# Filler matmuls between the mixing-phase TensorE steps to hold the PE clock up

A Trainium2 kernel in raw Bass, reviewed for correctness before it was run.

## The reference

~~~python
import jax, jax.numpy as jnp
from jax import lax
import numpy as np
D_MODEL = 1024
BATCH = 1
SEQ = 256
DEPTH = 1
PLE_DIM = 256
HEAD_DIM = 64
FOX_HEADS = 8
RWKV_HEADS = 8
FOX_WIDTH = FOX_HEADS * HEAD_DIM
RWKV_WIDTH = RWKV_HEADS * HEAD_DIM
MIX_WIDTH = FOX_WIDTH + RWKV_WIDTH
Q_BLOCK = 128
DECAY_LORA = 64
ICLR_LORA = 64
GATE_LORA = 128
FOX_IN = 4 * FOX_WIDTH + FOX_HEADS
RWKV_IN = 3 * RWKV_WIDTH + DECAY_LORA + ICLR_LORA + GATE_LORA
IN_WIDTH = FOX_IN + RWKV_IN
FOX_SPLIT_IDX = (FOX_WIDTH, 2 * FOX_WIDTH, 3 * FOX_WIDTH, 4 * FOX_WIDTH)
RWKV_SPLIT_IDX = (RWKV_WIDTH, 2 * RWKV_WIDTH, 3 * RWKV_WIDTH,
                  3 * RWKV_WIDTH + DECAY_LORA, 3 * RWKV_WIDTH + DECAY_LORA + ICLR_LORA)
N_EXPERTS = 32
TOP_K = 4
EXPERT_FF = 1024
SWIGLU_LIMIT = 7.0
SWIGLU_ALPHA = 1.702
MOE_BLOCK = 256
NORM_EPS = 1e-6
GN_EPS = 64e-5
kernel_name = "fox_rwkv7_hybrid_moe_ple_block"
def rmsnorm(x, g):
    xf = x.astype(jnp.float32)
    y = xf * lax.rsqrt(jnp.mean(xf * xf, axis=-1, keepdims=True) + NORM_EPS)
    return (y * g.astype(jnp.float32)).astype(x.dtype)
def token_shift(z):
    return jnp.pad(z[:, :-1], ((0, 0), (1, 0), (0, 0)))
def fox_attention(q, k, v, log_f):
    B, S, H, Dh = q.shape
    nblk = S // Q_BLOCK
    c = jnp.cumsum(log_f, axis=1)
    c_keys = c.transpose(0, 2, 1)
    qb = q.reshape(B, nblk, Q_BLOCK, H, Dh).transpose(1, 0, 2, 3, 4)
    cb = c.reshape(B, nblk, Q_BLOCK, H).transpose(1, 0, 3, 2)
    kpos = jnp.arange(S)
    scale = HEAD_DIM ** -0.5
    def block(args):
        i, q_i, c_i = args
        s = jnp.einsum('bqhd,bkhd->bhqk', q_i, k, preferred_element_type=jnp.float32) * scale
        s = s + (c_i[..., :, None] - c_keys[..., None, :])
        qpos = i * Q_BLOCK + jnp.arange(Q_BLOCK)
        s = jnp.where(kpos[None, :] <= qpos[:, None], s, -jnp.inf)
        pr = jax.nn.softmax(s, axis=-1)
        return jnp.einsum('bhqk,bkhd->bqhd', pr.astype(v.dtype), v)
    out = lax.map(block, (jnp.arange(nblk), qb, cb))
    return out.transpose(1, 0, 2, 3, 4).reshape(B, S, H, Dh)
def rwkv7_recurrence(r, w, k, v, a, b):
    B, S, H, N = r.shape
    def step(state, inp):
        r_t, w_t, k_t, v_t, a_t, b_t = inp
        sa = jnp.einsum('bhvk,bhk->bhv', state, a_t)
        state = (state * w_t[:, :, None, :] + sa[..., None] * b_t[:, :, None, :]
                 + v_t[..., None] * k_t[:, :, None, :])
        return state, jnp.einsum('bhvk,bhk->bhv', state, r_t)
    xs = tuple(t.transpose(1, 0, 2, 3) for t in (r, w, k, v, a, b))
    _, y = lax.scan(step, jnp.zeros((B, H, N, N), jnp.float32), xs)
    return y.transpose(1, 0, 2, 3)
def rwkv7_time_mix(z_all, mu, w0, w2, a0, a2, g2, k_k, k_a, r_k, ln_w, ln_b):
    B, S, _ = z_all.shape
    f32 = jnp.float32
    z = (z_all + (token_shift(z_all) - z_all) * mu).astype(f32)
    r, k, v, zw, za, zg = jnp.split(z, RWKV_SPLIT_IDX, axis=-1)
    w_log = -jax.nn.softplus(-(w0.astype(f32) + jnp.tanh(zw) @ w2.astype(f32))) - 0.5
    decay = jnp.exp(-jnp.exp(w_log))
    a = jax.nn.sigmoid(a0.astype(f32) + za @ a2.astype(f32))
    g = jax.nn.sigmoid(zg) @ g2.astype(f32)
    heads = lambda t: t.reshape(B, S, RWKV_HEADS, HEAD_DIM)
    kk = heads(k * k_k.astype(f32))
    kk = kk / jnp.maximum(jnp.sqrt(jnp.sum(kk * kk, axis=-1, keepdims=True)), 1e-12)
    k = k * (1.0 + (a - 1.0) * k_a.astype(f32))
    rh, kh, vh, ah = heads(r), heads(k), heads(v), heads(a)
    y = rwkv7_recurrence(rh, heads(decay), kh, vh, -kk, kk * ah)
    mean = jnp.mean(y, axis=-1, keepdims=True)
    var = jnp.mean(jnp.square(y - mean), axis=-1, keepdims=True)
    y = ((y - mean) * lax.rsqrt(var + GN_EPS)).reshape(B, S, RWKV_WIDTH)
    y = y * ln_w.astype(f32) + ln_b.astype(f32)
    bonus = jnp.sum(rh * kh * r_k.astype(f32), axis=-1, keepdims=True) * vh
    y = (y + bonus.reshape(B, S, RWKV_WIDTH)) * g
    return y.astype(z_all.dtype)
def moe_ffn(h, w_router, b_router, w_gu, b_gu, w_down, b_down):
    B, S, D = h.shape
    xt = h.reshape(-1, D)
    N = xt.shape[0]
    NK = N * TOP_K
    logits = (xt @ w_router).astype(jnp.float32) + b_router.astype(jnp.float32)
    top_val, top_idx = lax.top_k(logits, TOP_K)
    gates = jax.nn.softmax(top_val, axis=-1)
    flat_e = top_idx.reshape(-1)
    flat_tok = jnp.arange(NK) // TOP_K
    order = jnp.argsort(flat_e)
    e_sorted, tok_sorted, g_sorted = flat_e[order], flat_tok[order], gates.reshape(-1)[order]
    counts = jnp.bincount(flat_e, length=N_EXPERTS)
    group_start = jnp.cumsum(counts) - counts
    padded = ((counts + MOE_BLOCK - 1) // MOE_BLOCK) * MOE_BLOCK
    pad_end = jnp.cumsum(padded)
    pad_start = pad_end - padded
    dest = pad_start[e_sorted] + (jnp.arange(NK) - group_start[e_sorted])
    n_blocks = -(-NK // MOE_BLOCK) + N_EXPERTS
    P = n_blocks * MOE_BLOCK
    pad_tok = jnp.full((P,), N, jnp.int32).at[dest].set(tok_sorted.astype(jnp.int32))
    pad_gate = jnp.zeros((P,), jnp.float32).at[dest].set(g_sorted)
    block_e = jnp.clip(jnp.searchsorted(pad_end, jnp.arange(n_blocks) * MOE_BLOCK, side='right'),
                       0, N_EXPERTS - 1)
    def expert_block(args):
        idx, gt, e = args
        xb = jnp.take(xt, idx, axis=0, mode='fill', fill_value=0)
        hh = (xb @ w_gu[e] + b_gu[e]).astype(jnp.float32)
        glu = jnp.minimum(hh[:, :EXPERT_FF], SWIGLU_LIMIT)
        lin = jnp.clip(hh[:, EXPERT_FF:], -SWIGLU_LIMIT, SWIGLU_LIMIT)
        act = (glu * jax.nn.sigmoid(SWIGLU_ALPHA * glu) * (lin + 1.0)).astype(xt.dtype)
        return (act @ w_down[e] + b_down[e]).astype(jnp.float32) * gt[:, None]
    y_pad = lax.map(expert_block, (pad_tok.reshape(n_blocks, MOE_BLOCK),
                                   pad_gate.reshape(n_blocks, MOE_BLOCK), block_e))
    out = jnp.zeros((N, D), jnp.float32).at[pad_tok].add(y_pad.reshape(P, D), mode='drop')
    return out.astype(h.dtype).reshape(B, S, D)
def setup_inputs(seed: int = 0) -> dict:
    key = jax.random.key(seed)
    ks = iter(jax.random.split(key, 40))
    L = DEPTH
    f32 = jnp.float32
    def nrm(shape, scale):
        return jax.random.normal(next(ks), shape, f32) * scale
    def gain(shape):
        return 1.0 + nrm(shape, 0.05)
    def unif(shape, lo, hi):
        return jax.random.uniform(next(ks), shape, f32, minval=lo, maxval=hi)
    return {
        "x": nrm((BATCH, SEQ, D_MODEL), 1.0),
        "p": nrm((DEPTH, BATCH, SEQ, PLE_DIM), 1.0),
        "mix_norm": gain((L, D_MODEL)),
        "w_in": nrm((L, D_MODEL, IN_WIDTH), D_MODEL ** -0.5),
        "fox_f_bias": unif((L, FOX_HEADS), 1.0, 5.0),
        "fox_q_norm": gain((L, HEAD_DIM)),
        "fox_k_norm": gain((L, HEAD_DIM)),
        "rwkv_mu": unif((L, RWKV_IN), 0.0, 1.0),
        "rwkv_w0": unif((L, RWKV_WIDTH), -6.5, -1.5),
        "rwkv_w2": nrm((L, DECAY_LORA, RWKV_WIDTH), 0.1),
        "rwkv_a0": nrm((L, RWKV_WIDTH), 0.1),
        "rwkv_a2": nrm((L, ICLR_LORA, RWKV_WIDTH), 0.1),
        "rwkv_g2": nrm((L, GATE_LORA, RWKV_WIDTH), GATE_LORA ** -0.5),
        "rwkv_k_k": 0.85 + nrm((L, RWKV_WIDTH), 0.02),
        "rwkv_k_a": 1.0 + nrm((L, RWKV_WIDTH), 0.02),
        "rwkv_r_k": nrm((L, RWKV_HEADS, HEAD_DIM), 0.1),
        "rwkv_ln_w": gain((L, RWKV_WIDTH)),
        "rwkv_ln_b": nrm((L, RWKV_WIDTH), 0.01),
        "w_out": nrm((L, MIX_WIDTH, D_MODEL), MIX_WIDTH ** -0.5),
        "moe_norm": gain((L, D_MODEL)),
        "w_router": nrm((L, D_MODEL, N_EXPERTS), D_MODEL ** -0.5),
        "b_router": nrm((L, N_EXPERTS), 0.01),
        "w_gu": nrm((L, N_EXPERTS, D_MODEL, 2 * EXPERT_FF), D_MODEL ** -0.5),
        "b_gu": nrm((L, N_EXPERTS, 2 * EXPERT_FF), 0.01),
        "w_down": nrm((L, N_EXPERTS, EXPERT_FF, D_MODEL), EXPERT_FF ** -0.5),
        "b_down": nrm((L, N_EXPERTS, D_MODEL), 0.01),
        "ple_norm": gain((L, D_MODEL)),
        "w_ple_gate": nrm((L, D_MODEL, D_MODEL), D_MODEL ** -0.5),
        "w_ple_proj": nrm((L, PLE_DIM, D_MODEL), PLE_DIM ** -0.5),
        "final_norm": gain((D_MODEL,)),
    }
def reference(x, p, mix_norm, w_in, fox_f_bias, fox_q_norm, fox_k_norm, rwkv_mu, rwkv_w0, rwkv_w2,
              rwkv_a0, rwkv_a2, rwkv_g2, rwkv_k_k, rwkv_k_a, rwkv_r_k, rwkv_ln_w, rwkv_ln_b, w_out,
              moe_norm, w_router, b_router, w_gu, b_gu, w_down, b_down, ple_norm, w_ple_gate,
              w_ple_proj, final_norm):
    B, S, _ = x.shape
    for i in range(DEPTH):
        h = rmsnorm(x, mix_norm[i])
        z = h @ w_in[i]
        z_fox, z_rwkv = z[..., :FOX_IN], z[..., FOX_IN:]
        fq, fk, fv, fog, ff = jnp.split(z_fox, FOX_SPLIT_IDX, axis=-1)
        hd = lambda t: t.reshape(B, S, FOX_HEADS, HEAD_DIM)
        q = rmsnorm(hd(fq), fox_q_norm[i])
        k = rmsnorm(hd(fk), fox_k_norm[i])
        log_f = jax.nn.log_sigmoid(ff.astype(jnp.float32) + fox_f_bias[i].astype(jnp.float32))
        fox_out = fox_attention(q, k, hd(fv), log_f).reshape(B, S, FOX_WIDTH) * jax.nn.sigmoid(fog)
        rwkv_out = rwkv7_time_mix(z_rwkv, rwkv_mu[i], rwkv_w0[i], rwkv_w2[i], rwkv_a0[i], rwkv_a2[i],
                                  rwkv_g2[i], rwkv_k_k[i], rwkv_k_a[i], rwkv_r_k[i],
                                  rwkv_ln_w[i], rwkv_ln_b[i])
        x = x + jnp.concatenate([fox_out, rwkv_out], axis=-1) @ w_out[i]
        x = x + moe_ffn(rmsnorm(x, moe_norm[i]), w_router[i], b_router[i], w_gu[i], b_gu[i],
                        w_down[i], b_down[i])
        gate = jax.nn.sigmoid(rmsnorm(x, ple_norm[i]) @ w_ple_gate[i])
        x = x + gate * (p[i] @ w_ple_proj[i])
    return rmsnorm(x, final_norm)
_drawn_inputs = setup_inputs
def setup_inputs(seed=0):
    import zlib
    import numpy as np
    out = dict(_drawn_inputs(seed))
    spreads = {}
    factors = {'fox_q_norm': 3.666,
     'fox_k_norm': 3.784,
     'rwkv_k_k': 2.892,
     'rwkv_ln_b': 4.426,
     'b_gu': 8.0,
     'b_down': 8.0,
     'ple_norm': 6.95}
    for name, (base, spread) in spreads.items():
        noise = np.random.default_rng([zlib.crc32(name.encode()), seed]).standard_normal(out[name].shape)
        drawn = base * np.exp(spread * noise) if base else spread * noise
        out[name] = __import__('jax').numpy.asarray(drawn.astype(out[name].dtype))
    for name, factor in factors.items():
        out[name] = (out[name] * factor).astype(out[name].dtype)
    return out
~~~

## The kernel before

This version passed the check below.

Parts that the change does not touch are left out, as marked.

~~~python
from contextlib import ExitStack
import concourse.bass as bass
from concourse import mybir
F32 = mybir.dt.float32
F16 = mybir.dt.float16
I32 = mybir.dt.int32
ALU = mybir.AluOpType
ACT = mybir.ActivationFunctionType
AX = mybir.AxisListType
P = 128
D = 1024
SEQ = 256
TB = SEQ // P
KD = D // P
PLE = 256
HD = 64
NHEAD = 8
NJ = NHEAD * HD // P
CH = 64
NC = SEQ // CH
NE = 32
TOPK = 4
FF = 1024
KF = FF // P
LIMIT = 7.0
SALPHA = 1.702
EPS = 1e-6
GN_EPS = 64e-5
DECAY = 0.6065306597126334
SLOTS = 64
NCH = SEQ // SLOTS
NITEM = NE + SEQ * TOPK // SLOTS
IW = NITEM + 1
NSLOT = 6
NRAW = 3
WSCALE = 64.0
MARKS = 3
PW = 512
FAR = 1000.0
FOXW, RW0 = NHEAD * HD, 4 * NHEAD * HD + NHEAD
ZP = [(RW0 + 3 * FOXW, 256), (RW0 + FOXW, PW), (RW0, PW), (RW0 + 2 * FOXW, PW),
      (0, PW), (FOXW, PW), (3 * FOXW, PW), (2 * FOXW, PW)]
NPRE = len(ZP) + 2
Z_PIECE = [0] * 2 + [1] * 4 + [2] * 4 + [3] * 4 + [4] * 4 + [5] * 4 + [6] * 4
NZ = len(Z_PIECE)
N_SHIFT = 14
Z_DONE = [2, 6, 10, 14, 18, 22, 26, NZ + 3]
def layout(spec):
    at, out = 0, {}
    for name, n in spec:
        out[name] = (at, at + n)
        at += n
    return out, at
CONST, NCONST = layout([("ident", P), ("blk", P), ("inclT", CH), ("strictT", CH), ("m0", CH)]
                       + [(f"m{k}T", CH) for k in range(6)]
                       + [("eye", CH), ("causal", 3 * P), ("reset", SEQ), ("tri", P), ("ones", SEQ),
                          ("iota_s", 2 * SLOTS), ("delta", NHEAD), ("iota_i", IW), ("thr", 1), ("eval", 1),
                          ("far", P)])
PARAM, NPARAM = layout([("mix", KD), ("ple", KD), ("mu", N_SHIFT), ("w0", NJ), ("a0", NJ), ("k_k", NJ),
                        ("k_a", NJ), ("r_k", NJ), ("ln_w", NJ), ("ln_b", NJ), ("qn", 1), ("kn", 1), ("fb", 1)])
LEVELS = range(1, 6)
_heads = iter([("sc", 0), ("sc", 1)]
              + [x for h in range(NHEAD) for x in [("pt", h), ("o", h)] + [("sc", h + 2)] * (h + 2 < NHEAD)])
def take(n):
    return [x for _, x in zip(range(n), _heads)]
MIX_ORDER = [("vp", 0), ("z", 18), ("bp", 0), ("z", 19), ("kp", 0), ("z", 20), ("ma", 0), ("z", 21), ("mk", 0),
             ("z", 22), ("aa", 0), ("z", 23), ("q", 1), ("z", 24), ("t", 1), ("tt", 1), ("q", 2), ("z", 25),
             ("z", 26), ("t", 2), ("tt", 2), ("q", 3), ("z", 27), ("t", 3), ("tt", 3), ("z", 28), ("q", 4),
             ("qss", 0), ("t", 4), ("kss", 0), ("tt", 4), ("q", 5)]
MIX_ORDER += take(1) + [("tt", 5)] + take(1)
for _c in range(NC):
    MIX_ORDER += [("x", _c)] + take(1) + [("u", _c)] + take(1) + [("d", _c)] + take(1 + _c % 2) + [("y", _c)] + take(2)
MIX_ORDER += take(99)
PE_STEPS = ([f"hT{k}" for k in range(KD)] + ["z0", "z1"] + [f"z{n}" for n in range(2, 6)] + ["uwua"]
            + [f"z{n}" for n in range(6, 10)] + ["g", "ssk"] + [f"z{n}" for n in range(10, 18)] + ["bn"])
PE_STEPS += [f"{kind}{n}" for kind, n in MIX_ORDER]
PE_STEPS += ["mean", "var", "xo0", "xo1", "xo2", "xo3"] + [f"h2T{k}" for k in range(KD)]
PE_STEPS += ["logits", "rank", "rrT", "grT", "count", "pos", "ri", "gi", "ei"]
ON_VECTOR = {"ma": ["at"], "mk": ["mk"], "aa": ["aa", "mq1"], "z": [], "vp": [], "bp": [], "kp": [],
             "qss": ["qn", "ksqf"], "kss": ["kn", "ck0", "ck1"], "x": [], "y": []}
ON_SCALAR = {"vp": ["vp"], "bp": ["bp"], "kp": ["kp"], "qss": ["qrs"], "kss": ["krs"]}
mixv, mixa = [], []
for kind, n in MIX_ORDER:
    mixv += ON_VECTOR.get(kind, [])
    mixa += ON_SCALAR.get(kind, [])
    if kind == "z":
        mixa += [f"z{n}"]
        mixv += ["ffabs"] * (n == NZ) + ["fc", "qsq"] * (n == NZ + 2)
        mixa += ["ffe", "ffl"] * (n == NZ)
    elif kind == "q":
        mixv += [f"mq{n + 1}"] * (n < 5)
        mixa += [f"q{n}"]
    elif kind in ("t", "tt"):
        mixv += [f"{kind}{n}"]
    elif kind == "sc":
        mixv += [f"mx{n}"] + [f"ck{n + 2}"] * (n + 2 < NHEAD)
        mixa += [f"p{n}"]
    elif kind == "pt":
        mixv += [f"pr{n}"]
        mixa += [f"pt{n}"]
    elif kind == "o":
        mixv += [f"o{n}"] * (n % 2)
    elif kind == "u":
        mixv += [f"u{n}"]
    elif kind == "d":
        mixv += [f"s{n}"]
    elif kind in ("x", "y"):
        mixa += [f"{kind}{n}"]
DVE_STEPS = (["init", "rstd0", "hn0", "rstd1", "hn1"] + [f"hT{k}" for k in range(0, KD, 2)]
             + [f"sh{n}" for n in range(6)] + ["ksq", "scan"] + [f"sh{n}" for n in range(6, 10)] + ["kmax", "kk", "bprod"]
             + [f"sh{n}" for n in range(10, 14)] + ["tildes"]
             + mixv + ["cent", "vsq", "mix"] + [f"xo{g}" for g in range(4)]
             + ["rs2", "h2"] + [f"h2T{k}" for k in range(0, KD, 2)]
             + ["lg", "sel", "gr", "rr", "rrT", "valid", "oh", "tabs"])
ACT_STEPS = (["ssq0", "sd0", "ssq1", "sd1"] + [f"hT{k}" for k in range(1, KD, 2)]
             + [f"z{n}" for n in range(6)] + ["lz", "swaa"] + [f"z{n}" for n in range(6, 10)] + ["nk", "exps", "g"]
             + [f"z{n}" for n in range(10, 18)] + mixa
             + ["gsd", "ssq2", "sd2"] + [f"h2T{k}" for k in range(1, KD, 2)] + ["hh", "lex", "grT"])
def fox_rwkv7_moe_ple(nc, t, out):
    with ExitStack() as ctx:
        def sb(name, shape, dt=F32):
            return ctx.enter_context(nc.sbuf_tensor(name, shape, dt))
        def sem(name):
            return ctx.enter_context(nc.semaphore(name))
        PS = ctx.enter_context(nc.psum_tensor("PS", [P, 8, 512], F32))
        PSF = PS[:, :, :].rearrange("p b n -> p (b n)")
        ring = sb("ring", [P, NSLOT, KD * PW])
        con = sb("con", [P, NCONST])
        prm = sb("prm", [P, NPARAM])
        xq = sb("xq", [P, TB * D])
        hT = sb("hT", [P, KD, SEQ])
        B = sb("B", [P, 15, D])
        FG = sb("FG", [P, NJ, SEQ])
        FV = sb("FV", [P, TB, FOXW])
        rz = sb("rz", [P, 4, SEQ + 4])
        LZ = sb("LZ", [P, 2, SEQ])
        lora = sb("lora", [P, 2 * FOXW])
        wff = sb("wff", [P, KD, NHEAD])
        wr = sb("wr", [P, KD, NE])
        brt = sb("brt", [P, NE])
        S = sb("S", [P, 2, NJ * HD])
        XU = sb("XU", [P, 2, NJ * HD])
        WC = sb("WC", [P, NJ * NC])
        col = sb("col", [P, 32])
        epsc = sb("epsc", [P, 4])
        EI = sb("EI", [1, 64], I32)
        RI = sb("RI", [P, IW, TB])
        GI = sb("GI", [P, IW, TB])
        bcur = sb("bcur", [P, 16])
        bT = FG[:, :, :].rearrange("p a b -> p (a b)")[:, 0:NE * 16].rearrange("p (e n) -> p e n", n=16)
        def c_(name):
            return con[:, CONST[name][0]:CONST[name][1]]
        def p_(name, i=0):
            a = PARAM[name][0] + i
            return prm[:, a:a + 1]
        def b4(i):
            return B[:, i, :].rearrange("p (j t) -> p j t", j=NJ)
        def b16(i):
            return B[:, i, :].rearrange("p (g c) -> p g c", g=NJ * NC)
# ... lines 160 to 166 left out
        QT = xq[:, 0:D].rearrange("p (j t) -> p j t", j=NJ)
        KT = xq[:, D:2 * D].rearrange("p (j t) -> p j t", j=NJ)
        hn = B[:, 0:2, :]
        AR = B[:, 10:12, :].rearrange("p a n -> p (a n)").rearrange("p (g s c) -> p g s c", g=16, s=2)
# ... lines 171 to 185 left out
        fv2 = FV[:, :, :].rearrange("p a b -> p (a b)")
        def half(ap):
            return ap.bitcast(F16)
        HH = half(B[:, 12, :]).rearrange("p (b d) -> p b d", b=TB)
        HL = half(B[:, 13, :]).rearrange("p (b d) -> p b d", b=TB)
        xh, xl, ah, al = (half(fv2[:, a:a + 256]) for a in (0, 256, 512, 768))
        PM = half(rzf[:, 0:TB * SLOTS // 2]).rearrange("p (b t) -> p b t", b=TB)
        PG = rzf[:, 128:128 + 2 * TB * SLOTS].rearrange("p (b t) -> p b t", b=TB)
# ... lines 194 to 198 left out
        R = fv2[:, 0:24 * NE].rearrange("p (s e) -> p s e", e=NE)
        RRT, GRT = lora[:, 0:SEQ], lora[:, SEQ:2 * SEQ]
        SEL4 = lora[:, 2 * SEQ:3 * SEQ].rearrange("p (b n) -> p b n", b=TB)
        OH = lora[:, 768:768 + IW]
        TOP = lora[:, 832:848].rearrange("p (b n) -> p b n", b=TB)
        GTEQ = LZ[:, 0, 0:192]
# ... lines 205 to 240 left out
        TPE_STEPS = ["pp", "t0", "t1"] + [f"gate{g}" for g in range(4)]
        TDVE_STEPS = ["x30", "x31", "hT0", "hT1", "rstd"]
        TACT_STEPS = ["hT0", "ssq0", "hT1", "ssq1", "sd"]
# ... lines 244 to 257 left out
        def _(sp):
# ... lines 259 to 275 left out
            for q, before in ((0, 25), (1, NZ + 2), (2, 9)):
                sp.wait_ge(s_pe, pe_at[f"z{before}"])
                sp.dma_start(ring[:, q, :], t["we"][0, q]).then_inc(s_slot[q], 16)
            sp.wait_ge(s_pe, pe_at[f"sc{NHEAD - 1}"])
            sp.dma_start(xq[:, :], t["x"]).then_inc(s_x2, 16)
            sp.wait_ge(s_dve, dve_at[f"o{NHEAD - 1}"])
# ... lines 282 to 314 left out
        def _(pe):
            def fin(mm, name):
                finish(mm, "pe", name)
            ident = c_("ident")
            blk = c_("blk")
            pe.wait_ge(s_in, 32)
            for b in range(TB):
                pe.wait_ge(s_dve, dve_at[f"hn{b}"])
                for k in range(KD):
                    mm = pe.transpose(PS[:, k, b * P:(b + 1) * P], hn[:, b, k * P:(k + 1) * P], ident)
                    if b == TB - 1:
                        fin(mm, f"hT{k}")
# ... lines 327 to 338 left out
                w = ring[:, piece % NSLOT, 0:KD * width].rearrange("p (k c) -> p k c", k=KD)
                at = (n - Z_PIECE.index(piece)) * P if n < NZ else 0
                for k in range(KD):
                    flags = dict(start=(k == 0), stop=(k == KD - 1))
                    if n < NZ:
                        mm = pe.matmul(bank(n % 4, SEQ), w[:, k, at:at + P], hT[:, k, :], **flags)
                    elif n == NZ:
                        mm = pe.matmul(PS[0:NHEAD, n % 4, 0:SEQ], wff[:, k, :], hT[:, k, :], **flags)
                    else:
                        b = n - NZ - 1
                        mm = pe.matmul(bank(n % 4), hT[:, k, b * P:(b + 1) * P], w[:, k, :], **flags)
                fin(mm, f"z{n}")
            def sums(b0, src, name):
                for j in range(NJ):
                    mm = pe.matmul(PS[:, b0 + j // 2, (j % 2) * SEQ:(j % 2 + 1) * SEQ], blk, src[:, j, :],
                                   start=True, stop=True)
                fin(mm, name)
            for n in range(6):
                z(n)
            pe.wait_ge(s_act, act_at["lz"])
            pe.wait_ge(s_aux, 64)
            for j in range(NJ):
                cols = slice((j % 2) * SEQ, (j % 2 + 1) * SEQ)
                pe.matmul(PS[:, 4 + j // 2, cols], lora[0:64, j * P:(j + 1) * P], LZ[0:64, 0, :], start=True, stop=True)
                mm = pe.matmul(PS[:, 6 + j // 2, cols], lora[64:P, j * P:(j + 1) * P], LZ[64:P, 0, :],
                               start=True, stop=True)
            fin(mm, "uwua")
            for n in range(6, 10):
                z(n)
            pe.wait_ge(s_act, act_at["swaa"])
            for j in range(NJ):
                mm = pe.matmul(PS[:, 4 + j // 2, (j % 2) * SEQ:(j % 2 + 1) * SEQ],
                               lora[:, FOXW + j * P:FOXW + (j + 1) * P], LZ[:, 1, :], start=True, stop=True)
            fin(mm, "g")
            pe.wait_ge(s_dve, dve_at["ksq"])
            sums(6, b4(7), "ssk")
            for n in range(10, 18):
                z(n)
            pe.wait_ge(s_dve, dve_at["bprod"])
            pe.wait_ge(s_act, act_at["nk"])
            sums(6, b4(7), "bn")
            def per_head(b0, lhs, rhs, n=CH):
                for g in range(16):
                    for h2 in range(2):
                        rows = slice(64 * h2, 64 * h2 + 64)
                        f = PSF[rows, b0 * 512 + g * n:b0 * 512 + (g + 1) * n]
                        mm = pe.matmul(f, lhs(rows, g), rhs(rows, g), start=True, stop=True)
                return mm
            def eye(rows, g):
                return con[rows, CONST["ident"][0] + rows.start:CONST["ident"][0] + rows.stop]
            def blocks(i):
                return lambda rows, g: b16(i)[rows, g, :]
            pe.wait_ge(s_dve, dve_at["tildes"])
            pe.wait_ge(s_act, act_at["g"])
            def ar(rows, g):
                return AR[rows, g, :, :].rearrange("p s c -> p (s c)")
            def matrices(kind):
                if kind == "vp":
                    fin(per_head(4, blocks(2), eye), "vp0")
                elif kind == "bp":
                    fin(per_head(6, blocks(4), eye), "bp0")
                elif kind == "kp":
                    pe.wait_ge(s_act, act_at["vp"])
                    fin(per_head(4, blocks(1), eye), "kp0")
                elif kind == "ma":
                    pe.wait_ge(s_act, act_at["kp"])
                    fin(per_head(4, blocks(4), ar, 2 * CH), "ma0")
                elif kind == "mk":
                    pe.wait_ge(s_dve, dve_at["at"])
                    fin(per_head(4, blocks(1), ar, 2 * CH), "mk0")
                elif kind == "aa":
                    pe.wait_ge(s_dve, dve_at["mk"])
                    fin(per_head(4, lambda rows, g: AR[rows, g, 0, :], blocks(4)), "aa0")
                elif kind == "qss":
                    pe.wait_ge(s_dve, dve_at["qsq"])
                    pe.wait_ge(s_act, act_at[f"z{NZ + 2}"])
                    sums(0, rzf.rearrange("p (j t) -> p j t", j=NJ), "qss0")
                elif kind == "kss":
                    pe.wait_ge(s_dve, dve_at["ksqf"])
                    sums(2, rzf.rearrange("p (j t) -> p j t", j=NJ), "kss0")
            def level(kind, k):
                if kind == "q":
                    pe.wait_ge(s_dve, dve_at[f"tt{k - 1}" if k > 1 else "mq1"])
                    fin(per_head(4, blocks(1), blocks(8)), f"q{k}")
                elif kind == "t":
                    pe.wait_ge(s_act, act_at[f"q{k}"])
                    fin(per_head(6, blocks(14), blocks(4)), f"t{k}")
                else:
                    pe.wait_ge(s_act, act_at[f"q{k}"])
                    fin(per_head(4, blocks(4), blocks(14)), f"tt{k}")
            def head(kind, h):
                j, rows = h // 2, slice(64 * (h % 2), 64 * (h % 2) + 64)
                dec = slice(rows.start, rows.start + 40)
                if kind == "sc":
                    pe.wait_ge(s_dve, dve_at[f"ck{h}"])
                    for b in range(TB):
                        o = PS[:, h % 2, b * P:(2 * b + 1) * P]
                        n = (b + 1) * P
                        pe.matmul(o, QT[rows, j, b * P:(b + 1) * P], KT[rows, j, 0:n], start=True, stop=False)
                        mm = pe.matmul(o, CQ[dec, b * P:(b + 1) * P], CKh[dec, 0:n], start=False, stop=True)
                elif kind == "pt":
                    pe.wait_ge(s_dve, dve_at[f"pr{h}"])
                    for i in range(3):
                        mm = pe.transpose(PS[:, 2, i * P:(i + 1) * P], att[:, h % 2, i * P:(i + 1) * P], ident)
                else:
                    pe.wait_ge(s_act, act_at[f"pt{h}"])
                    if h % 2 == 0 and h >= 2:
                        pe.wait_ge(s_dve, dve_at[f"o{h - 1}"])
                    v = slice(h * HD, (h + 1) * HD)
                    pe.matmul(PS[rows, 3, 0:P], FV[:, 0, v], lzf[:, 0:P], start=True, stop=True)
                    pe.matmul(PS[rows, 3, P:2 * P], FV[:, 0, v], lzf[:, P:2 * P], start=True, stop=False)
                    mm = pe.matmul(PS[rows, 3, P:2 * P], FV[:, 1, v], lzf[:, 2 * P:3 * P], start=False, stop=True)
                fin(mm, f"{kind}{h}")
            def state(kind, c):
                def both(b0, pairs):
                    for j in range(NJ):
                        g = j * NC + c
                        for h2 in range(2):
                            rows = slice(64 * h2, 64 * h2 + 64)
                            for i, (lhs, rhs) in enumerate(pairs):
                                mm = pe.matmul(PS[rows, b0, j * 64:(j + 1) * 64], lhs(rows, g, j), rhs(rows, g, j),
                                               start=(i == 0), stop=(i == len(pairs) - 1))
                    return mm
                def blk_(i):
                    return lambda rows, g, j: b16(i)[rows, g, :]
                def of(x, s):
                    return lambda rows, g, j: x[rows, s, j * 64:(j + 1) * 64]
                def ar_(s):
                    return lambda rows, g, j: AR[rows, g, s, :]
                if kind == "x":
                    if c == 0:
                        pe.wait_ge(s_dve, dve_at["tt5"])
                    else:
                        pe.wait_ge(s_dve, dve_at[f"s{c - 1}"])
                    mm = both(4, [(ar_(0), of(S, c % 2)), (blk_(2), blk_(3))])
                elif kind == "u":
                    pe.wait_ge(s_act, act_at[f"x{c}"])
                    mm = both(5, [(blk_(14), of(XU, 0))])
                elif kind == "d":
                    pe.wait_ge(s_dve, dve_at[f"u{c}"])
                    mm = both(7, [(blk_(6), of(XU, 1)), (blk_(7), blk_(3))])
                else:
                    if c:
                        pe.wait_ge(s_act, act_at[f"y{c - 1}"])
                    mm = both(6, [(of(S, c % 2), ar_(1)), (of(XU, 1), blk_(12)), (blk_(3), blk_(13))])
                fin(mm, f"{kind}{c}")
            for kind, n in MIX_ORDER:
                if kind == "z":
                    z(n)
                elif kind in ("q", "t", "tt"):
                    level(kind, n)
                elif kind in ("sc", "pt", "o"):
                    head(kind, n)
                elif kind in ("x", "u", "d", "y"):
                    state(kind, n)
                else:
                    matrices(kind)
            def w_out(g, first):
                q, b = g // 2, g % 2
                w = ring[:, 4 + q, :].rearrange("p (k c) -> p k c", k=KD)
                for k in range(NJ) if first else range(NJ, KD):
                    mm = pe.matmul(bank(g), mixT[:, k, b * P:(b + 1) * P], w[:, k, :],
                                   start=(k == 0), stop=(k == KD - 1))
                return mm
            pe.wait_ge(s_act, act_at[f"y{NC - 1}"])
            sums(4, b4(8), "mean")
            pe.wait_ge(s_dve, dve_at[f"o{NHEAD - 1}"])
            pe.wait_ge(s_slot[4], 32)
            w_out(0, True)
            pe.wait_ge(s_dve, dve_at["vsq"])
            sums(6, b4(1), "var")
            w_out(1, True)
            pe.wait_ge(s_slot[5], 32)
            w_out(2, True)
            w_out(3, True)
            pe.wait_ge(s_dve, dve_at["mix"])
            for g in range(4):
                fin(w_out(g, False), f"xo{g}")
            pe.wait_ge(s_dve, dve_at["h2"])
            for k in range(KD):
                if k >= 4:
                    if k % 2:
                        pe.wait_ge(s_act, act_at[f"h2T{k - 4}"])
                    else:
                        pe.wait_ge(s_dve, dve_at[f"h2T{k - 4}"])
                for b in range(TB):
                    mm = pe.transpose(PS[:, 4 + k % 4, b * P:(b + 1) * P], H2[:, b, k * P:(k + 1) * P], ident)
                fin(mm, f"h2T{k}")
            pe.wait_ge(s_act, act_at[f"h2T{KD - 1}"])
            pe.wait_ge(s_dve, dve_at[f"h2T{KD - 2}"])
            for b in range(TB):
                for k in range(KD):
                    mm = pe.matmul(PS[:, 0, b * NE:(b + 1) * NE], h2T[:, k, b * P:(b + 1) * P], wr[:, k, :],
                                   start=(k == 0), stop=(k == KD - 1))
            fin(mm, "logits")
            pe.wait_ge(s_dve, dve_at["sel"])
            pe.matmul(PS[:, 1, 0:NE], c_("tri"), R[:, 2, :], start=True, stop=True)
            pe.matmul(PS[:, 1, NE:2 * NE], c_("tri"), R[:, 3, :], start=True, stop=False)
            fin(pe.matmul(PS[:, 1, NE:2 * NE], c_("ones")[:, 0:P], R[:, 2, :], start=False, stop=True), "rank")
            def rows4(i):
                return R[:, i:i + 4, :].rearrange("p a b -> p (a b)")
            pe.wait_ge(s_dve, dve_at["rr"])
            for b in range(TB):
                mm = pe.transpose(PS[:, 2, b * P:(b + 1) * P], rows4(4 + 4 * b), ident)
            fin(mm, "rrT")
            for b in range(TB):
                mm = pe.transpose(PS[:, 3, b * P:(b + 1) * P], rows4(12 + 4 * b), ident)
            fin(mm, "grT")
            for b in range(TB):
                mm = pe.matmul(PS[:, 4, 0:1], SEL4[:, b, :], c_("ones")[:, 0:1], start=(b == 0), stop=(b == 1))
            fin(mm, "count")
            pe.wait_ge(s_dve, dve_at["valid"])
            fin(pe.matmul(PS[:, 5, 0:1], c_("tri"), col[:, 20:21], start=True, stop=True), "pos")
            pe.wait_ge(s_dve, dve_at["oh"])
            pe.wait_ge(s_act, act_at["grT"])
            for b in range(TB):
                mm = pe.matmul(PS[:, 6, b * 64:b * 64 + IW], RRT[:, b * P:(b + 1) * P], OH, start=True, stop=True)
            fin(mm, "ri")
            for b in range(TB):
                mm = pe.matmul(PS[:, 7, b * 64:b * 64 + IW], GRT[:, b * P:(b + 1) * P], OH, start=True, stop=True)
            fin(mm, "gi")
            pe.matmul(PS[0:1, 1, 0:IW], c_("eval"), OH, start=True, stop=True)
            fin(pe.matmul(PS[0:1, 1, NITEM + 1:NITEM + 2], col[:, 20:21], c_("ones")[:, 0:1], start=True, stop=True), "ei")
            pe.wait_ge(s_dve, dve_at["tabs"])
            pe.wait_ge(s_bd, 16)
            for b in range(TB):
                for q in range(2):
                    mm = pe.matmul(bank(2 * q + b), GRT[0:NE, b * P:(b + 1) * P], bdn[:, q * 512:(q + 1) * 512],
                                   start=True, stop=True)
            for n in range(MARKS):
                mm = pe.matmul(bank(4), zpad[:, 0:P], zpad, start=True, stop=True)
                mm.then_inc(s_used, 1)
            def gather(n):
# ... lines 572 to 578 left out
            def scatter():
                for b in range(TB):
                    for q in range(2):
                        rows = slice(64 * q, 64 * q + 64)
                        mm = pe.matmul(bank(2 * q + b), GTs[rows, b * P:(b + 1) * P], ysb[rows, :],
                                       start=False, stop=False, skip_group_check=True)
                mm.then_inc(s_scat, 1)
            def parts(q):
                w = half(ring[:, NRAW + q % NRAW, :]).rearrange("p (s k c) -> p s k c", s=2, k=KD)
                return w[:, 0], w[:, 1]
            gather(1)
            last_item = pe.value_load(EI[0:1, NITEM + 1:NITEM + 2], min_val=NE - 1, max_val=NITEM - 1)
            def item(i, last=False):
# ... lines 592 to 605 left out
                pe.wait_ge(s_glu, i + 1)
                if not last:
                    gather(i + 2)
                pe.wait_ge(s_ysb, i + 1)
                pe.wait_ge(s_gt, i + 1)
                scatter()
                for b in range(TB):
                    mm = pe.transpose(PS[:, 5, b * P:(b + 1) * P], PG[:, b, :], ident)
                mm.then_inc(s_gtp, 1)
                pe.wait_ge(s_eact, i + 1)
# ... lines 616 to 625 left out
            with pe.Fori(0, last_item) as i:
                item(i)
            item(last_item, last=True)
            pe.wait_ge(s_ysb, last_item + 2)
            pe.wait_ge(s_gt, last_item + 2)
# ... lines 631 to 638 left out
            for b in range(TB):
                pe.wait_ge(s_tdve, tdve_at[f"x3{b}"])
                for k in range(KD):
                    mm = pe.transpose(PS[:, b + 2 * (k // 4), k % 4 * P:(k % 4 + 1) * P],
                                      xs[:, b, k * P:(k + 1) * P], ident)
                finish(mm, "tpe", f"t{b}")
            for b in range(TB):
# ... lines 646 to 654 left out
        def _(act):
# ... lines 656 to 720 left out
            for kind, n in MIX_ORDER:
# ... lines 722 to 732 left out
                elif kind == "qss":
                    pe_done("qss0")
                    fin(rsqrt(rzf, two(0), eps), "qrs")
                elif kind == "kss":
                    pe_done("kss0")
                    fin(rsqrt(rzf, two(2), eps), "krs")
                elif kind == "q":
                    pe_done(f"q{n}")
                    fin(act.activation(B[:, 4, :], two(4), ACT.Copy), f"q{n}")
                elif kind == "sc":
                    act.wait_ge(s_dve, dve_at[f"mx{n}"])
                    a, m, u = att[:, n % 2, :], 22 + 2 * (n % 2), 26 + 2 * (n % 2)
                    act.activation(a[:, 0:P], a[:, 0:P], ACT.Exp, bias=col[:, m:m + 1], accum_out=col[:, u:u + 1])
                    fin(act.activation(a[:, P:3 * P], a[:, P:3 * P], ACT.Exp, bias=col[:, m + 1:m + 2],
                                       accum_out=col[:, u + 1:u + 2]), f"p{n}")
                elif kind == "pt":
                    pe_done(f"pt{n}")
                    if n:
                        pe_done(f"o{n - 1}")
                    fin(act.activation(lzf, PS[:, 2, 0:3 * P], ACT.Copy), f"pt{n}")
                elif kind == "x":
                    pe_done(f"x{n}")
# ... lines 755 to 761 left out
            def high(i, q):
                act.wait_ge(s_slot[q % NRAW], 32 * i + (16 * ((2, 2, 1)[q % NRAW] + q // NRAW + 1)))
                if not isinstance(i, int):
                    act.wait_ge(s_used, 6 * i + (q + MARKS - 2))
                act.activation(half(ring[:, NRAW + q % NRAW, 0:2048]), ring[:, q % NRAW, :], ACT.Copy,
                               scale=WSCALE).then_inc(s_hi, 1)
            high(0, 0)
# ... lines 769 to 796 left out
            def item(i, last=False):
# ... lines 798 to 802 left out
                high(i, 5)
                if not last:
                    act.wait_ge(s_used, 6 * i + (4 + MARKS))
                    gathered(i + 2)
                    for q in range(3):
                        high(i + 1, q)
            with act.Fori(0, last_item) as i:
                item(i)
            item(last_item, last=True)
            output(6 * last_item + (6 + MARKS))
            def fin_t(ins, name):
# ... lines 814 to 841 left out
        def _(v):
# ... lines 843 to 856 left out
            def bc(name, g=16):
                return c_(name).unsqueeze(1).to_broadcast([P, g, CH])
            v.memset(epsc[:, 0:1], EPS)
            v.memset(epsc[:, 1:2], GN_EPS)
# ... lines 861 to 885 left out
            for j in range(NJ):
                ins = v.tensor_tensor_scan(b4(8)[:, j, :], c_("reset"), b4(3)[:, j, :], 0.0, ALU.mult, ALU.add)
            link(ins)
            fin(tt(B[:, 3, :], B[:, 8, :], B[:, 3, :], ALU.subtract), "scan")
# ... lines 890 to 925 left out
            def decay_rows(h):
                if h >= 2:
                    pe_done(f"sc{h - 2}")
                a = CONST["delta"][0] + h
                dec = slice(64 * (h % 2), 64 * (h % 2) + 40)
                fin(v.tensor_scalar(CKh[dec, :], CK[dec, :], con[dec, a:a + 1], None, ALU.mult), f"ck{h}")
            for kind, n in MIX_ORDER:
# ... lines 933 to 941 left out
                elif kind == "z" and n == NZ + 2:
                    act_done("ffl")
                    link(tt(tmp8[:, 0, :], tmp8[:, 2, :], tmp8[:, 1, :], ALU.subtract))
                    link(v.tensor_tensor_scan(CQ[0:8, :], c_("ones")[0:8, :], tmp8[:, 0, :], 0.0, ALU.mult, ALU.add))
                    v.tensor_copy(CQ[64:72, :], CQ[0:8, :])
                    v.tensor_scalar(CK[96:104, :], CQ[0:8, :], -1.0, None, ALU.mult)
                    fin(v.tensor_scalar(CK[32:40, :], CQ[0:8, :], -1.0, None, ALU.mult), "fc")
                    fin(tt(rzf, xq[:, 0:D], xq[:, 0:D], ALU.mult), "qsq")
                elif kind == "qss":
                    act_done("qrs")
                    normalise(0, "qn", HD ** -0.5, "qn")
                    fin(tt(rzf, xq[:, D:2 * D], xq[:, D:2 * D], ALU.mult), "ksqf")
                elif kind == "kss":
                    act_done("krs")
                    normalise(D, "kn", 1.0, "kn")
# ... lines 957 to 978 left out
                elif kind == "tt":
                    pe_done(f"tt{n}")
                    fin(tt(B[:, 14, :], two(4), B[:, 14, :], ALU.add), f"tt{n}")
                elif kind == "sc":
                    pe_done(f"sc{n}")
                    if n >= 2:
                        pe_done(f"pt{n - 2}")
                    a, m = att[:, n % 2, :], 22 + 2 * (n % 2)
                    link(tt(a, PS[:, n % 2, 0:3 * P], c_("causal"), ALU.add))
                    v.tensor_reduce(col[:, m:m + 1], a[:, 0:P], AX.X, ALU.max)
                    link(v.tensor_reduce(col[:, m + 1:m + 2], a[:, P:3 * P], AX.X, ALU.max))
                    fin(v.tensor_scalar(col[:, m:m + 2], col[:, m:m + 2], -1.0, None, ALU.mult), f"mx{n}")
                    if n + 2 < NHEAD:
                        decay_rows(n + 2)
                elif kind == "pt":
                    act_done(f"p{n}")
                    a, u = att[:, n % 2, :], 26 + 2 * (n % 2)
# ... lines 996 to 1025 left out
            def low(i, q):
                hi, lo = (half(ring[:, NRAW + q % NRAW, a:a + 2048]) for a in (0, 2048))
                v.wait_ge(s_hi, 6 * i + (q + 1))
                v.scalar_tensor_tensor(out=lo, in0=ring[:, q % NRAW, :], scalar=WSCALE, in1=hi,
# ... lines 1030 to 1053 left out
            LG = R[:, 0:2, :]
# ... lines 1055 to 1067 left out
            for b in range(TB):
                ins = v.tensor_tensor_scan(cum[:, b, :], c_("ones")[:, 0:NE], eq[:, b, :], 0.0, ALU.mult, ALU.add)
            link(ins)
            for b in range(TB):
# ... lines 1072 to 1074 left out
            SEL = R[:, 2:4, :]
            fin(tt(SEL, cum, gt, ALU.add), "sel")
            act_done("lex")
            EX = R[:, 20:22, :]
# ... lines 1079 to 1090 left out
            RT = R[:, 22:24, :]
            link(v.scalar_tensor_tensor(out=RT, in0=PS[:, 1, 0:2 * NE].rearrange("p (b e) -> p b e", b=TB), scalar=FAR,
                                        in1=SEL, op0=ALU.add, op1=ALU.mult))
            for b in range(TB):
                ins = tt(R[:, 4 + 4 * b:8 + 4 * b, :], RT[:, b, :].unsqueeze(1).to_broadcast([P, NCH, NE]),
                         c_("far").rearrange("p (c e) -> p c e", c=NCH), ALU.add)
            fin(ins, "rr")
            pe_done("rrT")
            fin(v.tensor_copy(RRT, PS[:, 2, 0:SEQ]), "rrT")
            pe_done("count")
            fin(v.tensor_scalar(col[:, 20:21], PS[:, 4, 0:1], c_("thr"), None, ALU.is_gt), "valid")
            pe_done("pos")
            link(v.tensor_copy(col[:, 21:22], PS[:, 5, 0:1]))
            fin(v.tensor_scalar(OH, c_("iota_i"), col[:, 21:22], col[:, 20:21], ALU.is_equal, ALU.mult), "oh")
            v.memset(zpad, 0.0)
            v.memset(GTs, 0.0).then_inc(s_gt, 1)
# ... lines 1107 to 1113 left out
            def select(i):
                for b in range(TB):
                    ins = v.tensor_scalar(PM[:, b, :], c_("iota_s")[:, 0:SLOTS], tab(RI, i, b), None, ALU.is_equal)
                ins.then_inc(s_sel, 1)
            def gathered(n):
# ... lines 1119 to 1125 left out
            LINKS = 6
            last_item = v.value_load(EI[0:1, NITEM + 1:NITEM + 2], min_val=NE - 1, max_val=NITEM - 1)
            def item(i, last=False):
# ... lines 1129 to 1140 left out
                v.wait_ge(s_gath, i + 1)
                if not last:
                    select(i + 1)
                for b in range(TB):
                    ins = v.tensor_scalar(PG[:, b, :], c_("iota_s"), tab(RI, i, b), tab(GI, i, b),
                                          ALU.is_equal, ALU.mult)
                link_i(ins)
# ... lines 1148 to 1160 left out
                low(i, 5)
                if not last:
                    gathered(i + 2)
                v.wait_ge(s_gtp, i + 1)
                v.wait_ge(s_scat, i + 1)
                v.tensor_copy(GTs, PS[:, 5, 0:SEQ]).then_inc(s_gt, 1)
                if not last:
                    for q in range(3):
                        low(i + 1, q)
                assert n[0] == LINKS, n
            with v.Fori(0, last_item) as i:
                item(i)
            item(last_item, last=True)
            def fin_t(ins, name):
                finish(ins, "tdve", name)
# ... lines 1176 to 1208 left out
def constants(np):
# ... lines 1210 to 1213 left out
    s, t = (p % CH), np.arange(CH)[None, :]
    put("ident", p == f)
    put("blk", p // HD == f // HD)
    put("inclT", s <= t)
# ... lines 1218 to 1225 left out
    put("tri", p < f)
    put("ones", 1.0)
    put("iota_s", np.arange(2 * SLOTS)[None, :] % SLOTS)
    h = np.arange(NHEAD)[None, :]
# ... lines 1230 to 1236 left out
def kernel(**inputs):
# ... lines 1238 to 1249 left out
    R_, K_, V_, L_ = mu[0:512], mu[512:1024], mu[1024:1536], mu[1536:1792]
    prm = np.zeros((P, NPARAM), np.float32)
    for name, w in [("mix", cols(a["mix_norm"][0])), ("ple", cols(a["ple_norm"][0])),
# ... lines 1253 to 1256 left out
                    ("qn", np.tile(a["fox_q_norm"][0], 2)[:, None]), ("kn", np.tile(a["fox_k_norm"][0], 2)[:, None])]:
# ... lines 1258 to 1276 left out
    for name, w in host.items():
        w = np.ascontiguousarray(w)
        arrays[f"in_{name}"] = w
        t[name] = nc.dram_tensor(f"in_{name}", w.shape, mybir.dt.from_np(w.dtype), kind="ExternalInput").ap()
    out = nc.dram_tensor("out_0", (SEQ, D), F32, kind="ExternalOutput").ap()
# ... lines 1282 to 1285 left out
~~~

## The change

The mixing phase interleaves short matmul steps with waits on VectorE and ScalarE, and in those gaps the PE clock gate can fall back to half rate. `keep_clock(n)` issues `n` small fp16 matmuls on constants already in SBUF. Their product goes to the last 128 columns of PSUM bank 1, which the score tiles leave unused, and nobody reads it. The table `CLOCK` sets how many fillers precede each kind of step. The two steps between the `qss` sums and the proof that ScalarE has read them are skipped, because `qss` fills the whole of bank 1.

~~~diff
--- before.py
+++ after.py
@@ -75,8 +75,9 @@
             + [f"z{n}" for n in range(6, 10)] + ["g", "ssk"] + [f"z{n}" for n in range(10, 18)] + ["bn"])
 PE_STEPS += [f"{kind}{n}" for kind, n in MIX_ORDER]
 PE_STEPS += ["mean", "var", "xo0", "xo1", "xo2", "xo3"] + [f"h2T{k}" for k in range(KD)]
 PE_STEPS += ["logits", "rank", "rrT", "grT", "count", "pos", "ri", "gi", "ei"]
+CLOCK = {"x": 12, "u": 10, "d": 8, "y": 0, "sc": 0, "pt": 0, "o": 6, "q": 12, "t": 8, "tt": 4}
 ON_VECTOR = {"ma": ["at"], "mk": ["mk"], "aa": ["aa", "mq1"], "z": [], "vp": [], "bp": [], "kp": [],
              "qss": ["qn", "ksqf"], "kss": ["kn", "ck0", "ck1"], "x": [], "y": []}
 ON_SCALAR = {"vp": ["vp"], "bp": ["bp"], "kp": ["kp"], "qss": ["qrs"], "kss": ["krs"]}
 mixv, mixa = [], []
@@ -415,8 +416,12 @@
                     sums(0, rzf.rearrange("p (j t) -> p j t", j=NJ), "qss0")
                 elif kind == "kss":
                     pe.wait_ge(s_dve, dve_at["ksqf"])
                     sums(2, rzf.rearrange("p (j t) -> p j t", j=NJ), "kss0")
+            def keep_clock(n):
+                for _ in range(n):
+                    pe.matmul(PS[:, 1, 3 * P:4 * P], half(ident[:, 0:64]), half(c_("ones")[:, 0:64]),
+                              start=True, stop=True)
             def level(kind, k):
                 if kind == "q":
                     pe.wait_ge(s_dve, dve_at[f"tt{k - 1}" if k > 1 else "mq1"])
                     fin(per_head(4, blocks(1), blocks(8)), f"q{k}")
@@ -482,8 +487,10 @@
                         pe.wait_ge(s_act, act_at[f"y{c - 1}"])
                     mm = both(6, [(of(S, c % 2), ar_(1)), (of(XU, 1), blk_(12)), (blk_(3), blk_(13))])
                 fin(mm, f"{kind}{c}")
             for kind, n in MIX_ORDER:
+                if (kind, n) not in (("t", 4), ("kss", 0)):
+                    keep_clock(CLOCK.get(kind, 0))
                 if kind == "z":
                     z(n)
                 elif kind in ("q", "t", "tt"):
                     level(kind, n)
~~~

## The check

The check is the build for the chip, then a run in the instruction-level simulator with its race detector on. The run must end, and the outputs must be finite and agree with the reference within bounds. The ways it can end:

A. it passes
B. a data race: two accesses to the same memory (SBUF, PSUM or DRAM) that nothing orders, a PSUM bank conflict among them
C. a semaphore race: a wait that different increments can meet, or an increment or clear that is not ordered with a wait and can change what the wait sees
D. deadlock or hang: instructions wait on each other for ever, whether the build finds the cycle, the simulator stops, or the run times out
E. NaN or inf turns up in an output or on the way
F. wrong values: finite, but they differ from the reference by more than the check allows
G. a read of memory that was never written or still holds another tile's data, or an access out of bounds
H. the build refuses the kernel: no space, an operand or instruction that the hardware rules do not allow, or a check of the builder such as low-precision accumulation
I. the chip stops the program with an error

## The review, before the run

**What the fillers touch.** Each filler reads `half(ident[:, 0:64])` and `half(c_("ones")[:, 0:64])`, both loaded before `pe.wait_ge(s_in, 32)`. It writes `PS[:, 1, 3 * P:4 * P]`, which is all four quadrants of bank 1, columns 384:512.

**Build and numerics.** Each bitcast gives 128 fp16 columns, so the matmul is 128×128×128 with one fp32 output inside one bank. The fp32 1.0 splits into fp16 0 and 1.875, so products are finite. Nothing reads columns 384:512 as a filler result. Safe.

**Accumulation bits.** `start=True` clears the written-bits of bank 1 in every quadrant. Fillers sit only between `MIX_ORDER` entries. The groups of `z`, `sc` and `qss` open and close inside one entry, so none is open. Clearing bits keeps data, and `sc` already does this between its two groups. Safe.

**Semaphores.** Fillers carry no `then_inc` and add no wait. Every count in `PE_STEPS` is unchanged, so deadlock and semaphore races are closed.

**Byte overlap with `qss`.** `sums(0, ...)` fills the whole of bank 1, and ScalarE reads it in `rsqrt(rzf, two(0), eps)`. `t4` is skipped and `kss` has no entry in `CLOCK`. `kss` then waits for `ksqf`, which VectorE issues after `act_done("qrs")`. The four fillers before `tt4` therefore follow the read. Safe.

**Byte overlap elsewhere.** `z21` and `z25` use columns 0:256 of bank 1, and odd `sc` steps use 0:384. No visible access shares a byte with a filler without order.

**Bank overlap.** This deserves the least trust. The Trainium skill's PSUM page says two engines may not touch the same bank and quadrant at once, even at disjoint columns, and that ordering must go by bank rather than address. The order around the odd score tiles expands to `sc0, tt5, sc1, x0, pt0, u0, ...`:

- After `sc1`, VectorE reads bank 1 with `link(tt(a, PS[:, n % 2, 0:3 * P], c_("causal"), ALU.add))`. PE goes straight to `keep_clock(12)` for `x0`.
- No PE wait lies between them. The wait inside `x0` comes after the fillers and names `tt5`, which VectorE finishes before `mx1`.
- The first wait that covers `mx1` is `pr0`, in `pt0`.
- Twelve 128-column fillers take at least about 0.67 µs warm. The 384-element PSUM read takes about 0.5 µs and starts on the same `sc1` completion, so the two should really overlap.

The pattern repeats after each later odd score. `sc3` is followed by ten fillers for `u1`, `sc5` by ten for `u2`, and `sc7` by eight for `d3`. None has a wait in between.

The `z` phase looks the same. ScalarE evacuates `z21` from bank 1. Before the twelve fillers of `q1`, the visible PE waits are `at` and `mk` on VectorE, plus whatever the omitted head of `z(n)` holds, probably `z18` and `z19`. The fillers of `t2` likewise follow `z25` closely.

**What the old code suggests.** The previous version keeps concurrent steps in separate banks: scores in 0/1, `pt` in 2, `o` in 3, and `x`, `u`, `y`, `d` in 4, 5, 6, 7. Up to `z25`, `z` uses half of each of four banks, and `h2T` waits for `k - 4` rather than using the free half. That fits a rule enforced by bank. The fillers are the first visible PE writes into a bank another engine may be reading.

**What would let it pass.** If the detector compares only bytes, every pair is ordered or disjoint and the values do not change.

Chances: A 0.34, B 0.59, C 0.01, D 0.01, E 0.005, F 0.01, G 0.01, H 0.02, I 0.005.

Forecast: B

## The result

The version failed with a data race.

~~~text
PsumBankConflict: PSUM bank conflict (core 0): PE WRITE(PS) and the earlier Activation READ(PS) both use PSUM bank 1, partitions 0-31, and nothing orders them: the earlier instruction is Activation instruction #49 and engine PE is only synchronized with Activation instructions through #47. Two engines may not access one 2048-byte PSUM bank within the same 32-partition quadrant at the same time, reads included and whether or not their bytes overlap (here partitions 0-127 on Activation and 0-127 on PE): the bank is one single-ported RAM per partition and the hardware does not arbitrate. On trn2 the NEFF runs to completion and NRT reports TRAINIUM_NC_ERROR_TYPE_PSUM_COLLISION (NRT_EXEC_COMPLETED_WITH_ERR, code 1004), a colliding read can return corrupted data and a colliding Activation or DVE write is mostly dropped; measured for every pairing of a PE write, an Activation read or write and a DVE read or write in one block, clean across quadrants and across banks. Order the two with a semaphore wait, or put them on different banks. (neuron-cc's scheduler fences such pairs, in a pass concourse does not run; Tile serializes the accesses to each PSUM bank.)
Prior Instruction I-3130 : ACT Activation wait:S[tensor_steps_done]>=38 out=[dt.float32@xq_set+1792:[[2048, 128], [1, 256]]] in=[dt.float32@PS_set+512:[[4096, 128], [1, 256]], 0, 1, 0] func=ActivationFunctionType.Copy  update:S[scalar_steps_done]++1
Current Instruction I-658 :  PE Matmult out=[dt.float32@PS_set+896:[[4096, 128], [1, 128]]] in=[dt.float16@con_set+3328:[[4470, 128], [1, 128]], dt.float16@con_set:[[4470, 128], [1, 128]]] start_tensor_calc=True stop_tensor_calc=True tile_size=(128, 128) tile_position=(0, 0) 
~~~

## The repair

A later version passed the same check. Against the failing version:

~~~diff
--- before.py
+++ after.py
@@ -411,21 +411,21 @@
                     pe.wait_ge(s_dve, dve_at["mk"])
                     fin(per_head(4, lambda rows, g: AR[rows, g, 0, :], blocks(4)), "aa0")
                 elif kind == "qss":
                     pe.wait_ge(s_dve, dve_at["qsq"])
                     pe.wait_ge(s_act, act_at[f"z{NZ + 2}"])
                     sums(0, rzf.rearrange("p (j t) -> p j t", j=NJ), "qss0")
                 elif kind == "kss":
                     pe.wait_ge(s_dve, dve_at["ksqf"])
                     sums(2, rzf.rearrange("p (j t) -> p j t", j=NJ), "kss0")
-            def keep_clock(n):
+            def keep_clock(b, n):
                 for _ in range(n):
-                    pe.matmul(PS[:, 1, 3 * P:4 * P], half(ident[:, 0:64]), half(c_("ones")[:, 0:64]),
+                    pe.matmul(PS[:, b, 3 * P:4 * P], half(ident[:, 0:64]), half(c_("ones")[:, 0:64]),
                               start=True, stop=True)
             def level(kind, k):
                 if kind == "q":
                     pe.wait_ge(s_dve, dve_at[f"tt{k - 1}" if k > 1 else "mq1"])
                     fin(per_head(4, blocks(1), blocks(8)), f"q{k}")
                 elif kind == "t":
                     pe.wait_ge(s_act, act_at[f"q{k}"])
                     fin(per_head(6, blocks(14), blocks(4)), f"t{k}")
                 else:
@@ -481,21 +481,29 @@
                     mm = both(5, [(blk_(14), of(XU, 0))])
                 elif kind == "d":
                     pe.wait_ge(s_dve, dve_at[f"u{c}"])
                     mm = both(7, [(blk_(6), of(XU, 1)), (blk_(7), blk_(3))])
                 else:
                     if c:
                         pe.wait_ge(s_act, act_at[f"y{c - 1}"])
                     mm = both(6, [(of(S, c % 2), ar_(1)), (of(XU, 1), blk_(12)), (blk_(3), blk_(13))])
                 fin(mm, f"{kind}{c}")
+            in_state = u_read = False
             for kind, n in MIX_ORDER:
-                if (kind, n) not in (("t", 4), ("kss", 0)):
-                    keep_clock(CLOCK.get(kind, 0))
+                if kind == "q" and n > 1:
+                    pe.wait_ge(s_dve, dve_at[f"t{n - 1}"])
+                    keep_clock(7, CLOCK[kind])
+                elif kind == "t":
+                    keep_clock(7, CLOCK[kind])
+                elif in_state:
+                    keep_clock(7 if u_read else 5, CLOCK.get(kind, 0))
+                    u_read = (u_read or kind == "u") and kind != "d"
+                in_state = in_state or kind == "x"
                 if kind == "z":
                     z(n)
                 elif kind in ("q", "t", "tt"):
                     level(kind, n)
                 elif kind in ("sc", "pt", "o"):
                     head(kind, n)
                 elif kind in ("x", "u", "d", "y"):
                     state(kind, n)
                 else:
~~~

## Why

**The fault.** `keep_clock` writes `PS[:, 1, 3 * P:4 * P]`, which is bank 1 on all four quadrants. It has no wait of its own, and the call `keep_clock(CLOCK.get(kind, 0))` stands before the step's own wait. Other engines read bank 1 in the mixing phase, and apart from the skip around `qss` nothing in the change orders the fillers after those reads.

**The two instructions.** The prior one waits for `tensor_steps_done` to reach 38. Counting `PE_STEPS`: `hT7` is 8, `z5` is 14, `uwua` 15, `z9` 19, `ssk` 21, `z17` 29, `bn` 30. Then come `vp0` 31, `z18` 32, `bp0` 33, `z19` 34, `kp0` 35, `z20` 36, `ma0` 37 and `z21` 38.

So the prior instruction is ScalarE's copy of `z21`, in bank 21 % 4 = 1. It reads `PS_set+512` for 256 columns. It writes `xq` from 1792, which is 1024 + 768, the fourth block of `KT`.

The PE write is at `PS_set+896` = 512 + 384, which is the filler. Its fp16 input at `con_set+3328` is fp32 column 1664, the start of `ones`. The columns 0:256 and 384:512 are disjoint, but the bank is the same.

**What PE knew.** ScalarE's order here is `kp`, `z20`, `z21`. PE's last visible wait on ScalarE before this point is `pe.wait_ge(s_act, act_at["kp"])` in the `ma` step. If each of these steps is one instruction, `kp`, `z20` and `z21` are #47, #48 and #49. That fits "only synchronized with Activation instructions through #47".

In `MIX_ORDER` the first kind with a non-zero `CLOCK` entry is `q`, and `q1` comes after `z21`, `mk0`, `z22`, `aa0` and `z23`. The reported write is therefore most likely one of the twelve fillers before `q1`.

**The repair.** `keep_clock(b, n)` takes a bank, and no filler uses bank 1 any more. That removes the reported conflict. Fillers before `q1`, before every `tt` and before `x0` are gone. The banks now used are 7 and 5, each at a point where its last reader has been waited for:

- Before `q2` to `q5`, the new line `pe.wait_ge(s_dve, dve_at[f"t{n - 1}"])` orders the fillers after VectorE's step on banks 6 and 7. The step's own wait on `tt{n-1}` comes later, so the fillers can run while VectorE does `tt`.
- Before `t`, bank 7 is covered by that same wait. For `t1` it is covered by the wait on `mk` in `aa`.
- In the state phase, `u_read` is true from a `u` step to the next `d`. While it is false the fillers use bank 5. Its earlier reader was waited for by `d` (on `u{c}`), or, for `c == 0`, by `x` (on `tt5`).
- While `u_read` is true VectorE may be reading bank 5, so the fillers use bank 7. `x` has already waited for `s{c-1}` there. For `c == 0`, `q5` has waited for `t4`.

This is a cure: every filler is either in another bank than the concurrent reads or behind a wait. The exclusion of `t4` and `kss` guarded the bytes of bank 1 and is no longer needed. The filler operands and the `CLOCK` numbers are unchanged.

**Not settled.** Some VectorE bodies are left out, so which banks `t`, `mk`, `u` and `s` read is inferred from the PE writes and the passing run. Whether the fillers after odd `sc` steps, racing VectorE's `tt(a, PS[:, n % 2, 0:3 * P], ...)`, would have been reported next was not run. No timing shows whether the fillers kept the clock up.

## On a chip

Yes, if the two accesses meet in time: the Trainium skill's PSUM page reports that a PE write and a ScalarE read on one bank and quadrant raise `PSUM_COLLISION` (status 1004) and that the read mostly returns wrong data, even at disjoint columns. Here that could corrupt part of `KT`. No run on a chip is shown, and several PE steps lie between `z21` and `q1`, so how often they would meet there is not known.

## The review in hindsight

The forecast was right. The deciding step was the bank paragraph, which took the rule as "ordering must go by bank rather than address" and then looked for a PE wait between a bank 1 read and the next fillers.

It put `sc1` before `x0` first, but the tool's report fits a place it named later: "ScalarE evacuates `z21` from bank 1. Before the twelve fillers of `q1`".

Its list, "the visible PE waits are `at` and `mk` on VectorE", holds for the steps between `z21` and `q1`. The last visible ScalarE wait, `pe.wait_ge(s_act, act_at["kp"])` in the `ma` step, stands before `z21` on PE, and `kp` precedes `z21` in ScalarE's order, so it does not cover that read.

## What to carry to other kernels

When a change adds PE writes to an unused part of a PSUM bank, list every engine that reads or writes any byte of that bank, and find the wait that orders each against the new write, before it or after it. Disjoint columns do not help, because the rule goes by bank and 32-partition quadrant. Filler work placed before a step's wait gets no ordering from that wait, so it needs a bank whose last use by another engine an earlier wait already covers.
